# A change to a kernel

A Trainium2 kernel in Tile. Each change is traced through the code before it is run; then its result is given, and at the end why.

## The inputs

From the reference program:

~~~python
D_MODEL = 1024
BATCH = 1
SEQ = 512
DEPTH = 1
CHUNK = 64
SUB_CHUNK = 16
HG_DK = 128
HG_HEADS = D_MODEL // HG_DK
HG_DV = D_MODEL // HG_HEADS
HG_FD = HG_HEADS * HG_DK
HG_DI = HG_HEADS * HG_DV
LB_TAIL_LOGIT = 2.0
GM_BLOCK = 128
GM_WIDTH = D_MODEL
GM_GROUPS = 8
GM_CG = GM_WIDTH // GM_GROUPS
D_FF = -(-8 * D_MODEL // (3 * 256)) * 256
IN_WIDTH = 2 * HG_FD + 2 * HG_DI + 2 * GM_WIDTH + 2 * D_MODEL
IN_SPLITS = (HG_FD, 2 * HG_FD, 2 * HG_FD + HG_DI, 2 * HG_FD + 2 * HG_DI,
             2 * HG_FD + 2 * HG_DI + GM_WIDTH, 2 * HG_FD + 2 * HG_DI + 2 * GM_WIDTH,
             2 * HG_FD + 2 * HG_DI + 2 * GM_WIDTH + D_MODEL)
DEEPNORM_ALPHA = (2.0 * DEPTH) ** 0.25
DEEPNORM_BETA = (8.0 * DEPTH) ** -0.25
LN_EPS = 1e-5
RMS_EPS = 1e-6
kernel_name = "hybrid_hgrn2_gmlp_deepnorm_adaln_block"
_first_inputs = setup_inputs
_narrow_inputs = setup_inputs
~~~

The reference program's inputs, by name, type and shape:

~~~text
x: float32 [1, 512, 1024]
c: float32 [1, 1024]
w_ada: float32 [1, 1024, 6144]
b_ada: float32 [1, 6144]
w_in: float32 [1, 1024, 8192]
b_gate: float32 [1, 2, 1024]
hgrn_lb_logits: float32 [2, 1024]
hgrn_norm_w: float32 [1, 128]
w_proj_a: float32 [1, 1024, 1024]
gmlp_ln_w: float32 [1, 1024]
gmlp_ln_b: float32 [1, 1024]
gmlp_ws: float32 [1, 8, 128, 128]
gmlp_bs: float32 [1, 8, 128]
w_proj_b: float32 [1, 1024, 1024]
w_out: float32 [1, 1024, 1024]
ln1_w: float32 [1, 1024]
ln1_b: float32 [1, 1024]
w_ffn_in: float32 [1, 1024, 5632]
w_ffn_out: float32 [1, 2816, 1024]
ln2_w: float32 [1, 1024]
ln2_b: float32 [1, 1024]
~~~

## The kernel

This version passes the check below. Parts that the changes do not touch are left out, as marked.

~~~python
from contextlib import ExitStack
import concourse.bass as bass
import concourse.tile as tile
from concourse import mybir
from concourse.masks import make_identity
F32 = mybir.dt.float32
F32R = mybir.dt.float32r
U8 = mybir.dt.uint8
AF = mybir.ActivationFunctionType
OP = mybir.AluOpType
AX = mybir.AxisListType
PSUM = bass.MemoryType.PSUM
P = 128
T = 512
NT = T // P
D = 1024
KT = D // P
NH = 8
DFF = 2816
NF = DFF // P
ALPHA = 2.0 ** 0.25
LN_EPS = 1e-5
RMS_EPS = 1e-6
LNEXP = "natural_log_exp_and_others"
SUBS = [(0, 16), (16, 32), (48, 48), (96, 64)]
SK = 160
def f32(ap):
    return ap.bitcast(F32)
class Big:
    def __init__(self, pool, n, dtype, name, tag):
        self.u = []
        self.add(pool, n, dtype, name, tag)
    def add(self, pool, n, dtype, name, tag):
        for _ in range(n // 4):
            self.u.append(pool.tile([P, 4, 512], dtype, name=f"{name}{len(self.u)}", tag=tag))
    def __getitem__(self, j):
        return self.u[j // 4][:, j % 4, :]
def body(ctx, tc, x, c, w_ada, b_ada, w_in, b_gate, lb_logits, norm_w, w_proj_a, g_ln_w, g_ln_b,
# ... lines 39 to 41 left out
    w_ada, b_ada, w_in, b_gate, norm_w = w_ada[0], b_ada[0], w_in[0], b_gate[0], norm_w[0]
    w_proj_a, g_ln_w, g_ln_b, g_ws, g_bs = w_proj_a[0], g_ln_w[0], g_ln_b[0], g_ws[0], g_bs[0]
    w_proj_b, w_out, ln1_w, ln1_b = w_proj_b[0], w_out[0], ln1_w[0], ln1_b[0]
    w_ffn_in, w_ffn_out, ln2_w, ln2_b = w_ffn_in[0], w_ffn_out[0], ln2_w[0], ln2_b[0]
    V, A, G, PE = nc.vector, nc.scalar, nc.gpsimd, nc.tensor
    cst = ctx.enter_context(tc.tile_pool(name="cst", bufs=1))
    st4 = ctx.enter_context(tc.tile_pool(name="st4", bufs=1))
    sm = ctx.enter_context(tc.tile_pool(name="sm", bufs=4))
    wp = ctx.enter_context(tc.tile_pool(name="wp", bufs=2))
    ua = ctx.enter_context(tc.tile_pool(name="ua", bufs=12))
    es_t = ExitStack()
    tmp = {"s2": es_t.enter_context(tc.tile_pool(name="st2", bufs=3)), "s4": es_t.enter_context(tc.tile_pool(name="sr", bufs=1)),
           "ada": ("adaacc", "adalo")}
    acc = ctx.enter_context(tc.tile_pool(name="acc", bufs=4, space=PSUM))
    side = ctx.enter_context(tc.tile_pool(name="side", bufs=4, space=PSUM))
    ctx.enter_context(tc.manual_schedule(engines={mybir.EngineType.PE, mybir.EngineType.SP}))
    def acc_ps():
        return acc.tile([P, 512], F32, name="acc")
    def side_ps():
        return side.tile([P, 512], F32, name="sps")
    def s2(name="s2"):
        return tmp["s2"].tile([P, 512], F32, name=name, tag="s2")
    def s4(shape, name):
        return tmp["s4"].tile(shape, F32, name=name, tag="s4")
    def ada_tile(name, dtype, i):
        if tmp["ada"] is None:
            return tmp["s2"].tile([P, 512], dtype, name=name, tag="s2")
        return tmp["s4"].tile([P, 512], dtype, name=name, tag=tmp["ada"][i], bufs=2 - i)
    def bcast_rows(dst, src_row, n):
        nc.sync.dma_start(dst, bass.AP(tensor=src_row.tensor, offset=src_row.offset, ap=[[0, P], [1, n]]))
    clock = [0]
    queued = [0]
    pending = []
    def later(n, fn):
        queued[0] += 1
        pending.append((clock[0] + n, queued[0], fn))
    def tick():
        clock[0] += 1
        run_due()
    def run_due(everything=False):
        while True:
            due = [e for e in pending if everything or e[0] <= clock[0]]
            if not due:
                return
            e = min(due, key=lambda e: e[:2])
            pending.remove(e)
            e[2]()
    class Block:
        def __init__(self, srcs, nk=8, ncol=256, pool=None, gate=None):
            self.srcs, self.nk, self.ncol, self.pool, self.gate = srcs, nk, ncol, pool, gate
            self.raw = self.hl = None
        def view(self, t):
            return t[:, 0:self.nk * self.ncol].rearrange("p (k c) -> p k c", k=self.nk)
        def load(self, nk=None):
            if self.raw is not None:
                return
            self.raw = self.view(wp.tile([P, 2048], F32, name="raw", tag="raw"))
            o = 0
            for s in self.srcs:
                n = s.shape[1]
                for k in range(0, self.nk, nk or self.nk):
                    m = nk or self.nk
                    nc.sync.dma_start(self.raw[:, k:k + m, o:o + n], s[k * P:(k + m) * P, :].rearrange("(k p) c -> p k c", p=P))
                o += n
        def split_part(self, k, n, eng=V):
            if self.hl is None:
                self.load()
                if self.pool is None:
                    self.hl = [self.view(wp.tile([P, 2048], F32R, name=m, tag=m)) for m in ("whi", "wlo")]
                else:
                    self.hl = [self.view(p.tile([P, 2048], F32R, name="wu", tag="u")) for p in self.pool()]
            hi, lo = self.hl
            if self.gate is not None:
                V.tensor_tensor(self.raw[:, k:k + n, :], self.raw[:, k:k + n, :],
                                self.gate()[:, None, :].to_broadcast([P, n, self.ncol]), OP.mult)
            A.activation(hi[:, k:k + n, :], self.raw[:, k:k + n, :], AF.Copy)
            eng.tensor_tensor(lo[:, k:k + n, :], self.raw[:, k:k + n, :], f32(hi[:, k:k + n, :]), OP.subtract)
        def split(self):
            if self.hl is None:
                n = self.nk // 2
                for k in (0, n):
                    self.split_part(k, n)
    class Factor:
        def __init__(self, w, n):
            self.w, self.n = w, n
            self.hl = None
        LOADS = {1: "11", 5: "12", 2: "21", 6: "22"}
        SUMS = {5: ("11", "12"), 6: ("11", "22"), 7: ("12", "22"), 4: ("21", "11")}
        WHERE = {1: "11", 5: "11", 2: "21", 6: "11", 7: "12", 4: "21", 3: "22"}
        def load(self):
            q = self.LOADS.get(self.n)
            if q is None or q in self.w["raw"]:
                return
            t = (wp.tile([P, 2048], F32, name="raw", tag="raw") if q[1] == "1" else
                 ua.tile([P, 2048], F32, name="rawq", tag="u")).rearrange("p (k c) -> p k c", k=4)
            self.w["raw"][q] = t
            k, c = (int(i) - 1 for i in q)
            nc.sync.dma_start(t, self.w["src"][k * 512:(k + 1) * 512, c * 512:(c + 1) * 512].rearrange("(k p) c -> p k c", p=P))
        def split(self):
            if self.hl is not None:
                return
            self.load()
            raw = self.w["raw"]
            self.hl = [wp.tile([P, 2048], F32R, name=m, tag=m).rearrange("p (k c) -> p k c", k=4) for m in ("whi", "wlo")]
            src = raw[self.WHERE[self.n]]
            for k in (0, 2):
                ks = slice(k, k + 2)
                if self.n in self.SUMS:
                    a, b = self.SUMS[self.n]
                    V.tensor_tensor(raw[a][:, ks], raw[a][:, ks], raw[b][:, ks], OP.add)
                split_act(src[:, ks], self.hl[0][:, ks], self.hl[1][:, ks])
    FACTORS = (1, 5, 2, 6, 7, 4, 3)
    def factors(wd):
        w = {"src": wd, "raw": {}}
        return [Factor(w, n) for n in FACTORS]
    blocks = []
    bpos = [0]
    def get(lag=1):
        n = bpos[0]
        bpos[0] += 1
        blocks[n].split()
        def ahead():
            if n + 1 < len(blocks):
                blocks[n + 1].split()
            if n + 2 < len(blocks):
                blocks[n + 2].load()
        later(lag, ahead) if lag else ahead()
        return blocks[n].hl
    def mm3(ps, ah, al, bh, bl, start, stop):
        PE.matmul(ps, ah, bh, start=start, stop=False)
        PE.matmul(ps, ah, bl, start=False, stop=False)
        PE.matmul(ps, al, bh, start=False, stop=stop)
    def gemm_w(ps, w, cl, ah, al, t0=0, t1=T):
        for k in range(KT):
            mm3(ps[:, t0:t1], w[0][:, k, cl], w[1][:, k, cl], ah[k][:, t0:t1], al[k][:, t0:t1], k == 0, k == KT - 1)
            if k % 4 == 3:
                tick()
    def gemm_t(ps, w, tt, ah, al, k0=0, k1=KT):
        s = slice(tt * P, tt * P + P)
        for k in range(k0, k1):
            mm3(ps, ah[k][:, s], al[k][:, s], w[0][:, k, :], w[1][:, k, :], k == 0, k == KT - 1)
        if k1 == KT:
            tick()
    SEC = {n: i * D for i, n in enumerate(["q", "f", "i", "g", "u", "v", "ga", "gb"])}
    NL = 6
    def wcols(wd, c0, n):
        return wd[:, c0:c0 + n]
    for k in range(0, KT, 2):
        blocks.append(Block([w_in[k * P:(k + 2) * P, SEC["u"]:SEC["u"] + NL * P]], 2, NL * P))
    blocks.append(Block([wcols(w_in, SEC["u"] + NL * P, 256)]))
    blocks += [Block([wcols(w_in, SEC["v"] + q * 256, 256)]) for q in range(4)]
    blocks += [Block([wcols(w_in, SEC["gb"] + q * 256, 256)]) for q in range(4)]
    blocks += [Block([wcols(w_proj_b, q * 256, 256)]) for q in range(4)]
    blocks += factors(wcols(w_in, SEC["i"], D))
    fqg = [wcols(w_in, SEC[s] + h * P, P) for h in range(NH) for s in "fqg"]
    blocks += [Block(fqg[2 * i:2 * i + 2]) for i in range(12)]
    blocks += [Block([wcols(w_in, SEC["ga"] + q * 256, 256)]) for q in range(4)]
    blocks += [Block([wcols(w_proj_a, q * 256, 256)]) for q in range(4)]
    blocks += [Block([wcols(w_out, q * 256, 256)], gate=lambda q=q: gate1[:, q * 256:(q + 1) * 256], pool=(None if q == 1 else (lambda: (ub, ua)) if q == 3 else (lambda: (ub, ub)))) for q in range(4)]
    KB = [(0, 4), (4, 4), (8, 4), (20, 2), (12, 4), (16, 4)]
    ident = cst.tile([P, P], F32, name="ident")
    make_identity(nc, ident)
    one = s2("one")[:, 0:P]
    V.memset(one, 1.0)
    ones_r = cst.tile([P, P], F32R, name="ones")
    V.tensor_copy(ones_r, one)
    ones = f32(ones_r)
    mhalf = cst.tile([P, 4], F32, name="mhalf")
    V.memset(mhalf, -0.5)
    cond = cst.tile([P, 8], F32, name="cond")
    nc.scalar.dma_start(cond, c[0].rearrange("(a p) -> p a", p=P))
    A.activation(cond, cond, AF.Silu)
    par = cst.tile([P, P], F32, name="par")
    bmod = cst.tile([P, 8, 2], F32, name="bmod")
    bmod2 = cst.tile([P, 8, 2], F32, name="bmod2")
    mod1 = cst.tile([P, 8, 2], F32, name="mod1")
    mod2 = cst.tile([P, 8, 2], F32, name="mod2")
    hbg = cst.tile([P, 17], F32, name="hbg")
    hnw = hbg[:, 16:17]
    prow = s2("prow")[:, 0:P]
    V.memset(prow, 0.0)
    R_ADA, R_BG, R_LB, R_NW = 0, 48, 64, 80
    nc.scalar.dma_start(prow[R_ADA:R_ADA + 48, :], b_ada.rearrange("(a b) -> a b", b=P))
    nc.scalar.dma_start(prow[R_BG:R_BG + 16, :], b_gate.rearrange("g (a b) -> (g a) b", b=P))
    nc.scalar.dma_start(prow[R_LB:R_LB + 16, :], lb_logits.rearrange("g (a b) -> (g a) b", b=P))
    nc.scalar.dma_start(prow[R_NW:R_NW + 1, :], norm_w.rearrange("(a b) -> a b", b=P))
    xt = [ua.tile([P, 2, D], F32, name=f"x{i}", tag="u") for i in range(2)]
    def xtile(tt):
        return xt[tt // 2][:, tt % 2, :]
    def load_x(tts):
        for tt in tts:
            nc.sync.dma_start(xtile(tt), x[tt * P:(tt + 1) * P, :])
    load_x((0, 1))
    def ln_stats(xa):
        st = sm.tile([P, 2, 6], F32, name="bst")
        for i in range(2):
            V.bn_stats(st[:, i, :], xa[:, i * 512:(i + 1) * 512])
        return ln_fin(st)[1]
    def ln_fin(st):
        mv = sm.tile([P, 2], F32, name="mv")
        V.bn_aggr(mv, st)
        rn = sm.tile([P, 2], F32, name="rn")
        V.tensor_scalar(rn[:, 0:1], mv[:, 1:2], LN_EPS, None, op0=OP.add)
        G.tensor_tensor(rn[:, 0:1], rn[:, 0:1], mhalf[:, 0:1], OP.pow)
        V.scalar_tensor_tensor(rn[:, 1:2], mv[:, 0:1], -1.0, rn[:, 0:1], op0=OP.mult, op1=OP.mult)
        return mv, rn
    def affine(xa, mv, rn, wb):
        V.scalar_tensor_tensor(xa, xa, mv[:, 0:1], wb[:, 0, :], op0=OP.subtract, op1=OP.mult)
        V.scalar_tensor_tensor(xa, xa, rn[:, 0:1], wb[:, 1, :], op0=OP.mult, op1=OP.add)
    def normalise(dst, src, rn):
        A.activation(dst, src, AF.Identity, bias=rn[:, 1:2], scale=rn[:, 0:1])
    def ada_load(src):
        n = src.shape[1]
        raw = []
        for h in range(2):
            r = ua.tile([P, 4, 512], F32, name="ada", tag="u")
            for i in range(n):
                nc.sync.dma_start(r[:, :, i * 512 // n:(i + 1) * 512 // n],
                                  src[512 * h:512 * h + 512, i, :].rearrange("(k p) c -> p k c", p=P))
            raw.append(r)
        return raw
    def ada_acc(src, run=True):
        raw = ada_load(src)
        a = ada_tile("adaacc", F32, 0)
        def step(k, act=None):
            r = raw[k // 4][:, k % 4, :]
            if act is not None:
                A.activation(act, r, AF.Copy, scale=cond[:, k:k + 1])
            elif k:
                V.scalar_tensor_tensor(a, r, cond[:, k:k + 1], a, op0=OP.mult, op1=OP.add)
            else:
                V.tensor_scalar(a, r, cond[:, k:k + 1], None, op0=OP.mult)
        if not run:
            return a, step
        for k in range(8):
            step(k)
        return a, None
    def ada_cols(k, m, b, s0, run=True):
        src = w_ada[:, s0 * D:(s0 + 2) * D].rearrange("r (s c) -> r s c", s=2)[:, :, k * P:(k + 2) * P]
        a, step = ada_acc(src, run)
        def fin(parts=None, b=b, js=(0, 1)):
            ps = side_ps().rearrange("p (o c) -> p o c", c=P)
            parts = parts or [a]
            for o, (j, i) in enumerate((j, i) for j in js for i in range(2)):
                for n, s in enumerate(parts):
                    PE.matmul(ps[:, o, :], s[:, i * 256 + j * P:i * 256 + (j + 1) * P], ones, start=n == 0, stop=n == len(parts) - 1)
            ks = slice(k + js[0], k + js[-1] + 1)
            V.tensor_tensor(m[:, ks, :], ps[:, 0:2 * len(js), 0].rearrange("p (k s) -> p k s", s=2), b[:, ks, :], OP.add)
        return fin if run else (fin, step)
    def ada_row(s0, q, g):
        a, _ = ada_acc(w_ada[:, s0 * D + q * 512:s0 * D + (q + 1) * 512].rearrange("r (s c) -> r s c", s=1))
        hi = ada_tile("adahi", F32R, 0)
        lo = ada_tile("adalo", F32R, 1)
        split_act(a, hi, lo)
        def fin():
            ps = side_ps()
            PE.matmul(ps, ones_r, hi, start=True, stop=False)
            PE.matmul(ps, ones_r, lo, start=False, stop=True)
            V.tensor_tensor(g[:, q * 512:(q + 1) * 512], g[:, q * 512:(q + 1) * 512], ps, OP.add)
        return fin
    def split_act(src, hi, lo):
        A.activation(hi, src, AF.Copy)
        V.tensor_tensor(lo, src, f32(hi), OP.subtract)
    uh = Big(ua, 8, F32R, "uh", "u")
    ul = Big(ua, 8, F32R, "ul", "u")
    es_b = ExitStack()
    ub = es_b.enter_context(tc.tile_pool(name="ub", bufs=5))
    gu = Big(ub, 8, F32, "gu", "u")
    lacc = [acc_ps() if j < 4 else side_ps() for j in range(NL)]
    tps = {}
    def warm(n):
        for _ in range(n):
            PE.matmul(lacc[NL - 1][:, 0:P], ones, ones, start=True, stop=True)
    def x_transpose(k, idle=()):
        tps[k] = side_ps()
        for tt in range(NT):
            if idle:
                warm(idle[tt])
            PE.transpose(tps[k][:, tt * P:(tt + 1) * P], xtile(tt)[:, k * P:(k + 1) * P], ident)
    def modulate(k):
        uf = s2("uf")
        A.activation(uf, tps[k], AF.Identity, bias=mod1[:, k, 0:1], scale=mod1[:, k, 1:2])
        A.activation(uh[k], uf, AF.Copy)
        V.tensor_tensor(ul[k], uf, f32(uh[k]), OP.subtract)
    def lead(k, w, half):
        js = [(lacc[j], slice(j * P, (j + 1) * P)) for j in range(half * NL // 2, (half + 1) * NL // 2)]
        wh, wl = w[0][:, k % 2, :], w[1][:, k % 2, :]
        for ps, cl in js:
            PE.matmul(ps, wh[:, cl], uh[k], start=k == 0, stop=False)
            PE.matmul(ps, wl[:, cl], uh[k], start=False, stop=False)
        for ps, cl in js:
            PE.matmul(ps, wh[:, cl], ul[k], start=False, stop=k == KT - 1)
    with tc.manual_schedule(engines={mybir.EngineType.DVE, mybir.EngineType.Activation, mybir.EngineType.Pool}):
        sts, mvs, rns = {}, {}, {}
        def x_stats(tt):
            sts[tt] = sm.tile([P, 2, 6], F32, name="bst")
            mvs[tt] = sm.tile([P, 2], F32, name="mv")
            rns[tt] = sm.tile([P, 2], F32, name="rn")
            for i in range(2):
                V.bn_stats(sts[tt][:, i, :], xtile(tt)[:, i * 512:(i + 1) * 512])
            V.bn_aggr(mvs[tt], sts[tt])
            V.tensor_scalar(rns[tt][:, 0:1], mvs[tt][:, 1:2], LN_EPS, None, op0=OP.add)
            V.tensor_scalar(rns[tt][:, 1:2], mvs[tt][:, 0:1], -1.0, None, op0=OP.mult)
            G.tensor_tensor(rns[tt][:, 0:1], rns[tt][:, 0:1], mhalf[:, 0:1], OP.pow)
            G.tensor_tensor(rns[tt][:, 1:2], rns[tt][:, 1:2], rns[tt][:, 0:1], OP.mult)
        def x_norm(tt):
            normalise(xtile(tt), xtile(tt), rns[tt])
        load_x((2, 3))
        ada = [ada_cols(0, mod1, bmod, 0, False)]
        blocks[0].load(1)
        for i in range(1, 3):
            ada.append(ada_cols(2 * i, mod1, bmod, 0, False))
            if i < 2:
                blocks[i].load()
        pps = side_ps()
        PE.transpose(pps[:, 0:P], prow, ident)
        for tt in range(NT):
# ... lines 359 to 367 left out
        def steps(p, k0, k1):
            for k in range(k0, k1):
                ada[p][1](k)
        fin, step = ada[0]
        prod = [s2("prod") for _ in range(2)]
        for k in range(8):
            step(k, prod[k - 6] if k >= 6 else None)
        blocks[0].split_part(0, 1)
        blocks[0].split_part(1, 1, G)
        x_transpose(0, (8, 6, 2, 2))
        fin(prod, js=(0,))
# ... lines 379 to 386 left out
        for p in range(KT // 2):
            k, w, nxt = 2 * p, blocks[p].hl, blocks[p + 1]
            more = k + 2 < KT
            blocks[p + 2].load()
            if p == 0:
                ada.append(ada_cols(6, mod1, bmod, 0, False))
            lead(k, w, 0)
            if more:
# ... lines 395 to 414 left out
            if more:
                x_transpose(k + 3)
        bpos[0] = KT // 2
    for j in range(NL):
        A.activation(gu[j], lacc[j], AF.Gelu)
    gate1 = st4.tile([P, D], F32, name="gate1", tag="gate")
    ada_jobs = [lambda k=k: ada_cols(k, mod2, bmod2, 3) for k in range(0, 8, 2)]
    ada_jobs += [lambda q=q: ada_row(2, q, gate1) for q in range(2)]
    def ada_next():
        if ada_jobs:
            later(4, ada_jobs.pop(0)())
    def zw(n, evac, ah=None, al=None, j0=0):
        for j in range(j0, j0 + n, 2):
            w = get()
            for i in range(2):
                ps = acc_ps()
                gemm_w(ps, w, slice(i * P, (i + 1) * P), ah or uh, al or ul)
                evac(j + i, ps)
    def zt(evac):
        for q in range(4):
            w = get()
            ada_next()
            for h in range(2):
                ps = acc_ps().rearrange("p (a b) -> p a b", a=2)
                for t in range(2):
                    gemm_t(ps[:, t, :], w, 2 * h + t, uh, ul)
                evac(h, q, ps)
    lnp = ua.tile([P, 2, D], F32, name="glnp", tag="u")
    bcast_rows(lnp[:, 0, :], g_ln_w, D)
    bcast_rows(lnp[:, 1, :], g_ln_b, D)
    bw = ua.tile([P, 2, D], F32, name="bw", tag="u")
    bsb = bw[:, 0, :].rearrange("p (g t) -> p g t", g=8)
    wT = bw[:, 1, :].rearrange("p (g t) -> p g t", g=8)
    bcast_rows(bw[:, 0, :], g_bs.rearrange("g t -> (g t)"), D)
    wst = s4([P, 8, P], "wst")
    nc.sync.dma_start(wst, g_ws.rearrange("g t s -> t g s"))
    V.memset(wst[0:64, :, 64:128], 0.0)
    bcast_rows(gate1, b_ada[2 * D:3 * D], D)
    def w_transpose():
        for h in range(2):
            ps = side_ps()
            for g in range(4):
                PE.transpose(ps[:, g * P:(g + 1) * P], wst[:, 4 * h + g, :], ident)
            V.tensor_copy(wT[:, 4 * h:4 * h + 4, :], ps.rearrange("p (g t) -> p g t", g=4))
    zw(8 - NL, lambda j, ps: A.activation(gu[j], ps, AF.Gelu), j0=NL)
    later(8, w_transpose)
    gv = [ub.tile([P, 2, D], F32, name=f"gv{i}", tag="u") for i in range(2)]
    zt(lambda h, q, ps: A.activation(gv[h][:, :, q * 256:(q + 1) * 256], ps, AF.Gelu))
    for tt in range(NT):
        va = gv[tt // 2][:, tt % 2, :]
        bst = sm.tile([P, 2, 6], F32, name="bst")
        for i in range(2):
            V.bn_stats(bst[:, i, :], va[:, i * 512:(i + 1) * 512])
        mv, rn = ln_fin(bst)
        affine(va, mv, rn, lnp)
    gmh = Big(ua, 8, F32R, "gmh", "u")
    gml = Big(ua, 8, F32R, "gml", "u")
    def spatial(g):
        ps = side_ps()
        for n in range(NT):
            PE.matmul(ps[:, n * P:(n + 1) * P], gv[n // 2][:, n % 2, g * P:(g + 1) * P], wT[:, g, :], start=True, stop=True)
        sv = s2("sv")
        V.tensor_tensor(sv.rearrange("p (n t) -> p n t", n=NT), ps.rearrange("p (n t) -> p n t", n=NT),
                        bsb[:, g:g + 1, :].to_broadcast([P, NT, P]), OP.add)
        V.tensor_tensor(sv, sv, gu[g], OP.mult)
        split_act(sv, gmh[g], gml[g])
    for g in range(8):
        later(8 + g, lambda g=g: spatial(g))
    gb = Big(ua, 8, F32, "gb", "u")
    zw(8, lambda j, ps: A.activation(gb[j], ps, AF.Tanh, bias=hbg[:, 8 + j:9 + j], scale=0.5))
    def ev_b(j, ps):
        V.scalar_tensor_tensor(gb[j], gb[j], 1.0, ps, op0=OP.add, op1=OP.mult)
    mix = {}
    def quarter(ap, i, j):
        return ap.u[j][:, :, i * 256:(i + 1) * 256]
    def mixes(pool):
        uq = {}
        def whole(i):
            t = pool.tile([P, 8, 256], F32, name="uq", tag="u")
            for j in range(2):
                uq[i, j] = t[:, 4 * j:4 * j + 4]
                V.tensor_tensor(uq[i, j], f32(quarter(uh, i, j)), f32(quarter(ul, i, j)), OP.add)
        def part(n, src):
            t = pool.tile([P, 2, 4, 256], F32R, name="mix", tag="u")
            mix[n] = [t[:, 0], t[:, 1]]
            split_act(src, *mix[n])
        def first():
            whole(1)
            uq["s"] = s4([P, 4, 256], "mixs")
            V.tensor_tensor(uq["s"], uq[1, 0], uq[1, 1], OP.subtract)
            part(5, uq["s"])
        def second():
            whole(0)
            V.tensor_tensor(uq[1, 0], uq[0, 0], uq[1, 0], OP.subtract)
            part(7, uq[1, 0])
        def third():
            V.tensor_tensor(uq[0, 0], uq["s"], uq[0, 0], OP.subtract)
            part(6, uq[0, 0])
        def fourth():
            V.tensor_tensor(uq[0, 1], uq[0, 1], uq[0, 0], OP.add)
            part(3, uq[0, 1])
        return [first, second, third, fourth]
    def zt7(dst):
        for n, (i, j) in ((1, (0, 0)), (2, (0, 1)), (4, (1, 1))):
            mix[n] = [quarter(uh, i, j), quarter(ul, i, j)]
        ps = {}
        def out(i, j, t):
            return dst(2 * i + t)[:, j * 512:(j + 1) * 512]
        for n in FACTORS:
            w = get()
            home = {1: "z", 2: "z", 5: "y", 3: "y"}.get(n, "x")
            if n in (1, 5, 6):
                ps[home] = [side_ps() if home == "y" else acc_ps() for _ in range(2)]
            for t in range(2):
                o = ps[home][t]
                s = slice(t * P, (t + 1) * P)
                ah, al = mix[n]
                for k in range(4):
                    for a, b in ((ah, w[0]), (ah, w[1]), (al, w[0])):
                        PE.matmul(o, a[:, k, s], b[:, k, :], start=n in (1, 5, 6) and k == 0 and a is ah and b is w[0],
                                  stop=n in (2, 4, 3) and k == 3 and a is al, skip_group_check=True)
                if n == 1:
                    A.activation(out(1, 0, t), o, AF.Copy)
                elif n == 2:
                    A.activation(out(0, 0, t), o, AF.Copy)
                elif n == 6:
                    V.tensor_tensor(out(0, 1, t), o, out(1, 0, t), OP.add)
                elif n == 7:
                    V.tensor_tensor(out(1, 1, t), o, out(1, 0, t), OP.add)
                    V.tensor_tensor(out(1, 1, t), ps["y"][t], out(1, 1, t), OP.subtract)
                elif n == 4:
                    V.tensor_tensor(out(1, 0, t), o, out(1, 0, t), OP.add)
                elif n == 3:
                    V.tensor_tensor(out(0, 1, t), o, out(0, 1, t), OP.subtract)
                tick()
    steps4 = mixes(ub)
    for q in range(4):
        ada_next()
        steps4[q]()
        zw(2, ev_b, gmh, gml, 2 * q)
    mb = gb
    vi = [ua.tile([P, 2, D], F32, name=f"vi{i}", tag="u") for i in range(2)]
    zt7(lambda tt: vi[tt // 2][:, tt % 2, :])
    run_due(True)
    assert not ada_jobs
    V.tensor_scalar(gate1, gate1, 0.5, None, op0=OP.mult)
    es_b.close()
    es_b = ExitStack()
    ub = es_b.enter_context(tc.tile_pool(name="ubh", bufs=1))
    ogh = Big(ua, 8, F32R, "ogh", "u")
    ogl = Big(ua, 8, F32R, "ogl", "u")
    lbc = cst.tile([P, 4, 8], F32, name="lbc")
    l01 = cst.tile([P, 5, 8], F32, name="l01")
    la, lbb = par[:, R_LB:R_LB + 8], par[:, R_LB + 8:R_LB + 16]
    tc.keep_in_program_order(V.tensor_tensor(l01[:, 0, :], la, lbb, OP.max))
    V.tensor_tensor(l01[:, 1, :], la, l01[:, 0, :], OP.subtract)
    V.tensor_tensor(l01[:, 2, :], lbb, l01[:, 0, :], OP.subtract)
    tc.keep_in_program_order(A.activation(l01[:, 1:3, :], l01[:, 1:3, :], AF.Exp))
    V.tensor_tensor(l01[:, 3, :], l01[:, 1, :], l01[:, 2, :], OP.add)
# ... lines 574 to 578 left out
    seg = ub.tile([P, T], F32, name="seg")
    V.memset(seg, 1.0)
    V.memset(seg.rearrange("p (c t) -> p c t", t=64)[:, :, 0:1], 0.0)
    mask = ub.tile([P, SK], U8, name="mask")
    io = s2("io")[:, 0:64]
    pi = cst.tile([P, 8], F32, name="pi")
    tc.keep_in_program_order(G.iota(io, pattern=[[1, 64]], base=0, channel_multiplier=0, allow_small_or_imprecise_dtypes=True))
    tc.keep_in_program_order(G.iota(pi[:, 0:1], pattern=[[0, 1]], base=0, channel_multiplier=1, allow_small_or_imprecise_dtypes=True))
    G.tensor_scalar(pi[:, 1:2], pi[:, 0:1], 64.0, -64.0, op0=OP.is_ge, op1=OP.mult)
    G.tensor_tensor(pi[:, 1:2], pi[:, 0:1], pi[:, 1:2], OP.add)
# ... lines 589 to 594 left out
    pc = ub.tile([P, NT, 64], F32, name="pc")
    pf = ub.tile([P, NT, P], F32, name="pf")
    V.memset(pc, 0.0)
    V.memset(pf, 0.0)
    def chunks(ap, n=64):
        return ap.rearrange("p (c t) -> p c t", t=n)
    def pair(ap):
        return ap.rearrange("p (t s c) -> p t s c", s=2, c=64)
    hs = [dict() for _ in range(NH)]
    def ut(d, n, bufs=1, shape=(P, T)):
        d[n] = ub.tile(list(shape), F32, name=n, tag=n, bufs=bufs)
        return d[n]
    def forget(h, ps):
        d = hs[h]
        th = s2("th")
        A.activation(th, ps, AF.Tanh, scale=0.5)
        lf = ut(d, "lf")
        A.activation(lf, th, AF.Ln, bias=lbc[:, 1, h:h + 1], scale=lbc[:, 0, h:h + 1])
        k = ut(d, "k")
        V.tensor_scalar(k, th, lbc[:, 2, h:h + 1], lbc[:, 0, h:h + 1], op0=OP.mult, op1=OP.add)
        C = ut(d, "C")
        V.tensor_tensor_scan(C, seg, lf, 0.0, OP.mult, OP.add)
        Cc = chunks(C)
        ref = sm.tile([P, 32], F32, name="ref", tag="ref", bufs=2)
# ... lines 619 to 634 left out
        dec = sm.tile([P, 8], F32, name="dec", tag="dec", bufs=2)
        V.tensor_copy(dec, chunks(e2)[:, :, 63])
        d["dv"] = dv = dec.rearrange("p (t s) -> p t s", s=2)
        d["dd"] = dd = sm.tile([P, 4], F32, name="dd", tag="dd", bufs=2)
# ... lines 639 to 642 left out
    def query(h, ps):
        d = hs[h]
        q = s2("q")
        A.activation(q, ps, AF.Tanh, scale=0.5)
        V.scalar_tensor_tensor(q, q, 1.0, ps, op0=OP.add, op1=OP.mult)
        V.tensor_tensor(d["qs"], d["qs"], q, OP.mult)
        q3 = ut(d, "q3", 1, (P, NT, 3, 64))
        V.tensor_tensor(q3[:, :, 0::2, :], pair(d["e2"]), pair(q), OP.mult)
        V.tensor_tensor(q3[:, 1:, 1, :], q3[:, 1:, 2, :], d["dv"][:, 1:, 0:1].to_broadcast([P, 3, 64]), OP.mult)
    def ogate(h, ps):
        g = ut(hs[h], "g", 2)
        A.activation(g, ps, AF.Tanh, scale=0.5)
        V.scalar_tensor_tensor(g, g, 1.0, ps, op0=OP.add, op1=OP.mult)
# ... lines 656 to 673 left out
    def key_transpose(h):
        d = hs[h]
        ktp = side_ps().rearrange("p (t s) -> p t s", t=4)
        for t in range(3):
            PE.transpose(ktp[:, t, :], d["k3"][:, t, 1:3, :].rearrange("p a b -> p (a b)"), ident)
        d["kd"] = s2("kd").rearrange("p (t s) -> p t s", t=4)
        A.activation(d["kd"][:, 0:3, :], ktp[:, 0:3, :], AF.Copy)
    def score_transpose(h):
        d = hs[h]
        ptp = side_ps().rearrange("p (t s) -> p t s", t=4)
        for t in range(NT):
            PE.transpose(ptp[:, t, :], pf[:, t, :], ident)
        d["pt"] = ut(d, "pt").rearrange("p (t s) -> p t s", t=4)
        A.activation(d["pt"], ptp, AF.Copy)
    def vh(h, t):
        return vi[t // 2][:, t % 2, h * P:(h + 1) * P]
    def state(h):
        d = hs[h]
        ups = side_ps().rearrange("p (t s) -> p t s", t=4)
        S = ut(d, "S", 1, (P, 3, P))
        for t in range(3):
            PE.matmul(ups[:, t, :], d["kd"][:, t, :], vh(h, t), start=True, stop=True)
        V.tensor_copy(S[:, 0, :], ups[:, 0, :])
        for t in range(1, 3):
            V.scalar_tensor_tensor(S[:, t, :], S[:, t - 1, :], d["dd"][:, t:t + 1], ups[:, t, :], op0=OP.mult, op1=OP.add)
    def read(h):
        d = hs[h]
        ops = side_ps().rearrange("p (t s) -> p t s", t=4)
        for t in range(NT):
            PE.matmul(ops[:, t, :], d["pt"][:, t, :], vh(h, t), start=True, stop=t == 0)
            if t:
                PE.matmul(ops[:, t, :], d["q3"][:, t, 0:2, :].rearrange("p a b -> p (a b)"), d["S"][:, t - 1, :],
                          start=False, stop=True)
        sq = s2("sq")
        A.activation(sq, ops.rearrange("p t s -> p (t s)"), AF.Square)
        ss = sm.tile([P, 4], F32, name="ss", tag="ss", bufs=2)
# ... lines 710 to 712 left out
        d["on"] = ut(d, "on").rearrange("p (t s) -> p t s", t=4)
        V.tensor_tensor(d["on"], ops, ss[:, :, None].to_broadcast([P, 4, P]), OP.mult)
    def gated(h):
        d = hs[h]
        otp = side_ps()
        for t in range(NT):
            PE.transpose(otp[:, t * P:(t + 1) * P], d["on"][:, t, :], ident)
        V.scalar_tensor_tensor(d["g"], otp, hnw, d["g"], op0=OP.mult, op1=OP.mult)
        split_act(d["g"], ogh[h], ogl[h])
    LAGS = ((3, key_transpose), (4, scores), (4, state), (6, score_transpose), (8, read), (12, gated))
    w = None
    for i in range(3 * NH):
        h = i // 3
        if i % 2 == 0:
            w = get()
        ps = acc_ps()
        gemm_w(ps, w, slice((i % 2) * P, (i % 2 + 1) * P), uh, ul)
        (forget, query, ogate)[i % 3](h, ps)
        if i % 3 == 1:
            for n, fn in LAGS:
                later(n - (2 if n > 9 and h == NH - 1 else 0), lambda h=h, fn=fn: fn(h))
    def ev_ga(j, ps):
        A.activation(ga[j], ps, AF.Tanh, bias=hbg[:, j:j + 1], scale=0.5)
    ga = Big(ua, 4, F32, "ga", "u")
    zw(4, ev_ga)
    run_due(True)
    es_b.close()
    es_t.close()
    es_b = ExitStack()
    tmp.update(s2=es_b.enter_context(tc.tile_pool(name="ft2", bufs=6)), s4=es_b.enter_context(tc.tile_pool(name="ft4", bufs=1)), ada=None)
    ub = es_b.enter_context(tc.tile_pool(name="ubf", bufs=5))
    ga.add(ub, 4, F32, "ga", "u")
    zw(4, ev_ga, j0=4)
    mh = Big(ua, 8, F32R, "mh", "u")
    ml = Big(ua, 8, F32R, "ml", "u")
    def ev_a(j, ps):
        V.scalar_tensor_tensor(ga[j], ga[j], 1.0, ps, op0=OP.add, op1=OP.mult)
        V.tensor_tensor(ga[j], ga[j], mb[j], OP.add)
        split_act(ga[j], mh[j], ml[j])
    zw(8, ev_a, ogh, ogl)
    h1 = [ua.tile([P, 2, D], F32, name=f"h1{i}", tag="u") for i in range(2)]
    def h1t(tt):
        return h1[tt // 2][:, tt % 2, :]
    for tt in range(NT):
        nc.sync.dma_start(h1t(tt), x[tt * P:(tt + 1) * P, :])
    l1 = ua.tile([P, 2, D], F32, name="l1p", tag="u")
    bcast_rows(l1[:, 0, :], ln1_w, D)
    bcast_rows(l1[:, 1, :], ln1_b, D)
    wo = [get() for q in range(4)]
    NG = NF // 2
    raws = {}
    def ffn_load(*names):
        for n in names:
            g = int(n[1:])
            raws[n] = (wp.tile([P, 2048], F32, name="raw", tag="raw") if n[0] == "a" else
                       ua.tile([P, 2048], F32, name="rawu", tag="u")).rearrange("p (k c) -> p k c", k=8)
            c0 = g * 256 + (DFF if n[0] == "b" else 0)
            nc.sync.dma_start(raws[n], wcols(w_ffn_in, c0, 256).rearrange("(k p) c -> p k c", p=P))
    ffn_load("a1", "a0")
    ufh = [ua.tile([P, 8, 256], F32, name=f"ufh{i}", tag="u") for i in range(2)]
    left = {}
    def left_tile(pool, n):
        left[n] = pool.tile([P, 2, 4, 256], F32R, name=f"left{n}", tag="u")
    def left_split(n, src, ts):
        split_act(src, left[n][:, 0, :, ts], left[n][:, 1, :, ts])
    def ahead_of_weights():
        return tc.high_priority(offset=400)
    def modulate2(tt, un):
        with ahead_of_weights():
            modulate2_first(tt, un)
        modulate2_second(tt)
    def modulate2_first(tt, un):
        h, ts = tt // 2, slice(tt % 2 * P, (tt % 2 + 1) * P)
        for hf in range(2):
            tp = side_ps().rearrange("p (k t) -> p k t", k=4)
            for k in range(4):
                kk = 4 * hf + k
                PE.transpose(tp[:, k, :], un[:, kk * P:(kk + 1) * P], ident)
            for k in range(4):
                kk = 4 * hf + k
                dst = ufh[h][:, kk, ts]
                A.activation(dst, tp[:, k, :], AF.Identity, bias=mod2[:, kk, 0:1], scale=mod2[:, kk, 1:2])
            if not h:
                if tt == 0:
                    left_tile(ua, 1 + hf)
                left_split(1 + hf, ufh[0][:, 4 * hf:4 * hf + 4, ts], ts)
    def modulate2_second(tt):
# ... lines 800 to 825 left out
        for tt in range(2):
# ... lines 827 to 829 left out
    def pre_modulate(tt):
        ht = h1t(tt)
        with ahead_of_weights():
            uns[tt] = s4([P, D], "un")
            for hf in range(2):
                sl = slice(hf * 512, (hf + 1) * 512)
                normalise(uns[tt][:, sl], ht[:, sl], rn2[tt])
    for tt in range(NT):
        ht = h1t(tt)
        bst = sm.tile([P, 2, 6], F32, name="bst")
# ... lines 840 to 853 left out
        later(mlag[tt], lambda tt=tt: modulate2(tt, uns[tt]))
    t2s = {}
    def sums(g, which, eng):
        ra, rb = raws[f"a{g}"], raws[f"b{g}"]
        if which == 1:
            ins = eng.tensor_tensor(ra[:, 0:4], ra[:, 0:4], rb[:, 0:4], OP.add)
        elif which == 2:
            t2s[g] = s4([P, 4, 256], "t2")
            ins = eng.tensor_tensor(t2s[g], ra[:, 0:4], rb[:, 4:8], OP.add)
        elif which == 3:
            ins = eng.tensor_tensor(rb[:, 0:4], rb[:, 0:4], rb[:, 4:8], OP.add)
        else:
            ins = eng.tensor_tensor(ra[:, 4:8], ra[:, 4:8], t2s[g], OP.add)
    prods = {}
    nprod = [0]
    WHERE = {1: ("a", 0), 2: ("a", 4), 3: ("b", 4), 4: ("a", 4), 5: ("a", 0), 7: ("b", 0), 9: ("b", 0)}
    def wsplit(g, n):
        s = t2s[g] if n == 6 else raws[WHERE[n][0] + str(g)][:, WHERE[n][1]:WHERE[n][1] + 4]
        if n in (9, 3) and g == 0:
            t = ua.tile([P, 2, 4, 256], F32R, name="prod0", tag="u")
        else:
            t = wp.tile([P, 2, 4, 256], F32R, name="prod", tag=("whi", "wlo")[nprod[0] % 2])
            nprod[0] += 1
        split_act(s, t[:, 0], t[:, 1])
        prods[g, n] = t
    banks = {}
    def product(g, w, a, name, first, last, side):
        if first:
            banks[g, name] = (side_ps() if side else acc_ps()).rearrange("p (a t) -> p a t", a=2)
        ps = banks[g, name]
        for i in range(2):
            cl = slice(i * P, (i + 1) * P)
            for k in range(4):
                for wi, ai in ((0, 0), (1, 0), (0, 1)):
                    st = (i, k, wi, ai)
                    PE.matmul(ps[:, i, :], w[:, wi, k, cl], a[:, ai, k, :], start=first and st == (0, 0, 0, 0),
                              stop=last and st == (1, 3, 0, 1), skip_group_check=True)
            tick()
    hid = []
    part = {}
    def half(g, h):
        return hid[g // 2][:, g % 2 * 2:g % 2 * 2 + 2, h * 256:(h + 1) * 256]
    def wide(t):
        return t.rearrange("p (a t) -> p a t", a=2)
    def collect(g, n):
        d = part.setdefault(g, {})
        ps = {k: banks.get((g, k)) for k in "xyz"}
# ... lines 901 to 917 left out
        if n == 4:
            V.tensor_tensor(d["p1"], ps["x"], d["p1"], OP.add)
            A.activation(d["p1"], d["p1"], AF.Silu)
            if g % 2 == 0:
                hid.append(ua.tile([P, 4, 512], F32, name=f"hid{g // 2}", tag="u"))
# ... lines 923 to 926 left out
    PLAIN = {("a", 0, 0): (1, 1), ("a", 0, 1): (2, 2), ("b", 0, 0): (9, 1), ("b", 0, 1): (3, 2),
             ("a", 1, 0): (1, 8), ("a", 1, 1): (2, 4), ("b", 1, 0): (9, 8), ("b", 1, 1): (3, 4)}
    def plain(c, h, kh):
        n, m = PLAIN[c, h, kh]
        product(0, prods[0, n], left[m], c + str(h), kh == 0, kh == 1, c == "b")
        if c == "b" and kh == 1:
            sa = wide(s2("sa0"))
            A.activation(sa, banks[0, f"a{h}"], AF.Silu)
            if not hid:
                hid.append(ua.tile([P, 4, 512], F32, name="hid0", tag="u"))
            V.tensor_tensor(half(0, h), banks[0, f"b{h}"], sa, OP.mult)
# ... lines 938 to 962 left out
    HOME = {1: "z", 2: "z", 6: "x", 7: "x", 4: "x", 5: "y", 3: "y"}
# ... lines 964 to 972 left out
        product(g, prods.pop((g, n)), left[n], HOME[n], n in (1, 6, 5), n in (2, 4, 3), HOME[n] == "y")
# ... lines 974 to 980 left out
    gate2 = st4.tile([P, D], F32, name="gate2", tag="gate")
    bcast_rows(gate2, b_ada[5 * D:6 * D], D)
    hsp = {}
    def hid_split(j):
        n = min(4, NF - 4 * j)
        hsp[j] = [p.tile([P, 4, 512], F32R, name="hs", tag="u") for p in ((ub, ub) if j < 2 else (ua, ub) if j == 2 else (ua, ua))]
        for i in range(0, n, 2):
            split_act(hid[j][:, i:i + 2], hsp[j][0][:, i:i + 2], hsp[j][1][:, i:i + 2])
    stf = [sm.tile([P, 2, 6], F32, name=f"stf{tt}", bufs=1) for tt in range(NT)]
    def ffn_mm(ps, w, k0, n, tt, cl=slice(0, 512)):
        s = slice(tt * P, (tt + 1) * P)
        for k in range(n):
            kk = k0 + k
            uh_, ul_ = hsp[kk // 4]
            mm3(ps[:, cl], uh_[:, kk % 4, s], ul_[:, kk % 4, s], w[0][:, k, cl], w[1][:, k, cl], kk == 0, kk == KB[-1][0] + KB[-1][1] - 1)
# ... lines 996 to 1009 left out
    for hf in range(2):
        if hf:
            l2 = ua.tile([P, 2, D], F32, name="l2p", tag="u")
            bcast_rows(l2[:, 0, :], ln2_w, D)
            bcast_rows(l2[:, 1, :], ln2_b, D)
        ps = [acc_ps() for _ in range(NT)]
# ... lines 1016 to 1029 left out
        for tt in range(NT):
# ... lines 1031 to 1034 left out
_INS = ["x", "c", "w_ada", "b_ada", "w_in", "b_gate", "hgrn_lb_logits", "hgrn_norm_w", "w_proj_a",
        "gmlp_ln_w", "gmlp_ln_b", "gmlp_ws", "gmlp_bs", "w_proj_b", "w_out", "ln1_w", "ln1_b",
        "w_ffn_in", "w_ffn_out", "ln2_w", "ln2_b"]
_OUTS = [((1, 512, 1024), "float32")]
def kernel(**inputs):
# ... lines 1040 to 1044 left out
    for name in _INS:
        a = _np.ascontiguousarray(inputs[name])
        arrays[f"in_{name}_dram"] = a
        args.append(nc.dram_tensor(f"in_{name}_dram", a.shape, mybir.dt.from_np(a.dtype), kind="ExternalInput").ap())
    for i, (shape, dtype) in enumerate(_OUTS):
        dt = mybir.dt.from_np(_np.dtype(dtype))
        args.append(nc.dram_tensor(f"out_{i}_dram", shape, dt, kind="ExternalOutput").ap())
# ... lines 1052 to 1056 left out
~~~

## The check

Each version is built for the chip and then run in the instruction-level simulator with its race detector on. The run must end, and the outputs must be finite and agree with the reference within bounds. A version can fail by a data race, a semaphore race, a deadlock, NaN or inf, wrong values, a read of memory that it has not written, or a refusal by the build. The simulator fills memory that was never written with NaN and refuses most reads of bytes that still belong to an earlier tile. Tile gives a tile its slot at its first write; tiles of one tag take their slots in the order in which the code first writes them, while other ready work may be reordered; a deadlock over slots is found when the kernel is built.

## Change 1, to the kernel above

~~~diff
--- before.py
+++ after.py
@@ -150,7 +150,7 @@
                     a, b = self.SUMS[self.n]
                     V.tensor_tensor(raw[a][:, ks], raw[a][:, ks], raw[b][:, ks], OP.add)
                 split_act(src[:, ks], self.hl[0][:, ks], self.hl[1][:, ks])
-    FACTORS = (1, 5, 2, 6, 7, 4, 3)
+    FACTORS = (1, 2, 5, 6, 7, 4, 3)
     def factors(wd):
         w = {"src": wd, "raw": {}}
         return [Factor(w, n) for n in FACTORS]
@@ -189,7 +189,7 @@
     for k in range(0, KT, 2):
         blocks.append(Block([w_in[k * P:(k + 2) * P, SEC["u"]:SEC["u"] + NL * P]], 2, NL * P))
     blocks.append(Block([wcols(w_in, SEC["u"] + NL * P, 256)]))
-    blocks += [Block([wcols(w_in, SEC["v"] + q * 256, 256)]) for q in range(4)]
+    blocks += factors(wcols(w_in, SEC["v"], D))
     blocks += [Block([wcols(w_in, SEC["gb"] + q * 256, 256)]) for q in range(4)]
     blocks += [Block([wcols(w_proj_b, q * 256, 256)]) for q in range(4)]
     blocks += factors(wcols(w_in, SEC["i"], D))
@@ -251,6 +251,7 @@
     def normalise(dst, src, rn):
         A.activation(dst, src, AF.Identity, bias=rn[:, 1:2], scale=rn[:, 0:1])
     def ada_load(src):
+        ua = ada_pool[0]
         n = src.shape[1]
         raw = []
         for h in range(2):
@@ -302,6 +303,7 @@
     def split_act(src, hi, lo):
         A.activation(hi, src, AF.Copy)
         V.tensor_tensor(lo, src, f32(hi), OP.subtract)
+    ada_pool = [ua]
     uh = Big(ua, 8, F32R, "uh", "u")
     ul = Big(ua, 8, F32R, "ul", "u")
     es_b = ExitStack()
@@ -418,11 +420,11 @@
     for j in range(NL):
         A.activation(gu[j], lacc[j], AF.Gelu)
     gate1 = st4.tile([P, D], F32, name="gate1", tag="gate")
-    ada_jobs = [lambda k=k: ada_cols(k, mod2, bmod2, 3) for k in range(0, 8, 2)]
-    ada_jobs += [lambda q=q: ada_row(2, q, gate1) for q in range(2)]
+    ada_jobs = [lambda q=q: ada_row(2, q, gate1) for q in range(2)]
+    ada_jobs += [lambda k=k: ada_cols(k, mod2, bmod2, 3) for k in range(0, 8, 2)]
     def ada_next():
         if ada_jobs:
-            later(4, ada_jobs.pop(0)())
+            later(7, ada_jobs.pop(0)())
     def zw(n, evac, ah=None, al=None, j0=0):
         for j in range(j0, j0 + n, 2):
             w = get()
@@ -430,60 +432,6 @@
                 ps = acc_ps()
                 gemm_w(ps, w, slice(i * P, (i + 1) * P), ah or uh, al or ul)
                 evac(j + i, ps)
-    def zt(evac):
-        for q in range(4):
-            w = get()
-            ada_next()
-            for h in range(2):
-                ps = acc_ps().rearrange("p (a b) -> p a b", a=2)
-                for t in range(2):
-                    gemm_t(ps[:, t, :], w, 2 * h + t, uh, ul)
-                evac(h, q, ps)
-    lnp = ua.tile([P, 2, D], F32, name="glnp", tag="u")
-    bcast_rows(lnp[:, 0, :], g_ln_w, D)
-    bcast_rows(lnp[:, 1, :], g_ln_b, D)
-    bw = ua.tile([P, 2, D], F32, name="bw", tag="u")
-    bsb = bw[:, 0, :].rearrange("p (g t) -> p g t", g=8)
-    wT = bw[:, 1, :].rearrange("p (g t) -> p g t", g=8)
-    bcast_rows(bw[:, 0, :], g_bs.rearrange("g t -> (g t)"), D)
-    wst = s4([P, 8, P], "wst")
-    nc.sync.dma_start(wst, g_ws.rearrange("g t s -> t g s"))
-    V.memset(wst[0:64, :, 64:128], 0.0)
-    bcast_rows(gate1, b_ada[2 * D:3 * D], D)
-    def w_transpose():
-        for h in range(2):
-            ps = side_ps()
-            for g in range(4):
-                PE.transpose(ps[:, g * P:(g + 1) * P], wst[:, 4 * h + g, :], ident)
-            V.tensor_copy(wT[:, 4 * h:4 * h + 4, :], ps.rearrange("p (g t) -> p g t", g=4))
-    zw(8 - NL, lambda j, ps: A.activation(gu[j], ps, AF.Gelu), j0=NL)
-    later(8, w_transpose)
-    gv = [ub.tile([P, 2, D], F32, name=f"gv{i}", tag="u") for i in range(2)]
-    zt(lambda h, q, ps: A.activation(gv[h][:, :, q * 256:(q + 1) * 256], ps, AF.Gelu))
-    for tt in range(NT):
-        va = gv[tt // 2][:, tt % 2, :]
-        bst = sm.tile([P, 2, 6], F32, name="bst")
-        for i in range(2):
-            V.bn_stats(bst[:, i, :], va[:, i * 512:(i + 1) * 512])
-        mv, rn = ln_fin(bst)
-        affine(va, mv, rn, lnp)
-    gmh = Big(ua, 8, F32R, "gmh", "u")
-    gml = Big(ua, 8, F32R, "gml", "u")
-    def spatial(g):
-        ps = side_ps()
-        for n in range(NT):
-            PE.matmul(ps[:, n * P:(n + 1) * P], gv[n // 2][:, n % 2, g * P:(g + 1) * P], wT[:, g, :], start=True, stop=True)
-        sv = s2("sv")
-        V.tensor_tensor(sv.rearrange("p (n t) -> p n t", n=NT), ps.rearrange("p (n t) -> p n t", n=NT),
-                        bsb[:, g:g + 1, :].to_broadcast([P, NT, P]), OP.add)
-        V.tensor_tensor(sv, sv, gu[g], OP.mult)
-        split_act(sv, gmh[g], gml[g])
-    for g in range(8):
-        later(8 + g, lambda g=g: spatial(g))
-    gb = Big(ua, 8, F32, "gb", "u")
-    zw(8, lambda j, ps: A.activation(gb[j], ps, AF.Tanh, bias=hbg[:, 8 + j:9 + j], scale=0.5))
-    def ev_b(j, ps):
-        V.scalar_tensor_tensor(gb[j], gb[j], 1.0, ps, op0=OP.add, op1=OP.mult)
     mix = {}
     def quarter(ap, i, j):
         return ap.u[j][:, :, i * 256:(i + 1) * 256]
@@ -514,7 +462,7 @@
             V.tensor_tensor(uq[0, 1], uq[0, 1], uq[0, 0], OP.add)
             part(3, uq[0, 1])
         return [first, second, third, fourth]
-    def zt7(dst):
+    def zt7(dst, fn=None):
         for n, (i, j) in ((1, (0, 0)), (2, (0, 1)), (4, (1, 1))):
             mix[n] = [quarter(uh, i, j), quarter(ul, i, j)]
         ps = {}
@@ -533,30 +481,83 @@
                     for a, b in ((ah, w[0]), (ah, w[1]), (al, w[0])):
                         PE.matmul(o, a[:, k, s], b[:, k, :], start=n in (1, 5, 6) and k == 0 and a is ah and b is w[0],
                                   stop=n in (2, 4, 3) and k == 3 and a is al, skip_group_check=True)
+                done = None
                 if n == 1:
                     A.activation(out(1, 0, t), o, AF.Copy)
                 elif n == 2:
-                    A.activation(out(0, 0, t), o, AF.Copy)
+                    A.activation(out(0, 0, t), o, fn or AF.Copy)
                 elif n == 6:
                     V.tensor_tensor(out(0, 1, t), o, out(1, 0, t), OP.add)
                 elif n == 7:
-                    V.tensor_tensor(out(1, 1, t), o, out(1, 0, t), OP.add)
-                    V.tensor_tensor(out(1, 1, t), ps["y"][t], out(1, 1, t), OP.subtract)
+                    done = out(1, 1, t)
+                    V.tensor_tensor(done, o, out(1, 0, t), OP.add)
+                    V.tensor_tensor(done, ps["y"][t], done, OP.subtract)
                 elif n == 4:
-                    V.tensor_tensor(out(1, 0, t), o, out(1, 0, t), OP.add)
+                    done = out(1, 0, t)
+                    V.tensor_tensor(done, o, done, OP.add)
                 elif n == 3:
-                    V.tensor_tensor(out(0, 1, t), o, out(0, 1, t), OP.subtract)
+                    done = out(0, 1, t)
+                    V.tensor_tensor(done, o, done, OP.subtract)
+                if done is not None and fn:
+                    A.activation(done, done, fn)
                 tick()
+    lnp = ua.tile([P, 2, D], F32, name="glnp", tag="u")
+    bcast_rows(lnp[:, 0, :], g_ln_w, D)
+    bcast_rows(lnp[:, 1, :], g_ln_b, D)
+    bw = ua.tile([P, 2, D], F32, name="bw", tag="u")
+    bsb = bw[:, 0, :].rearrange("p (g t) -> p g t", g=8)
+    wT = bw[:, 1, :].rearrange("p (g t) -> p g t", g=8)
+    bcast_rows(bw[:, 0, :], g_bs.rearrange("g t -> (g t)"), D)
+    wst = s4([P, 8, P], "wst")
+    nc.sync.dma_start(wst, g_ws.rearrange("g t s -> t g s"))
+    V.memset(wst[0:64, :, 64:128], 0.0)
+    bcast_rows(gate1, b_ada[2 * D:3 * D], D)
+    def w_transpose():
+        for h in range(2):
+            ps = side_ps()
+            for g in range(4):
+                PE.transpose(ps[:, g * P:(g + 1) * P], wst[:, 4 * h + g, :], ident)
+            V.tensor_copy(wT[:, 4 * h:4 * h + 4, :], ps.rearrange("p (g t) -> p g t", g=4))
+    zw(8 - NL, lambda j, ps: A.activation(gu[j], ps, AF.Gelu), j0=NL)
+    w_transpose()
+    for fn in mixes(ua):
+        fn()
+    gv = [ub.tile([P, 2, D], F32, name=f"gv{i}", tag="u") for i in range(2)]
+    zt7(lambda tt: gv[tt // 2][:, tt % 2, :], AF.Gelu)
+    for tt in (2, 3, 0, 1):
+        va = gv[tt // 2][:, tt % 2, :]
+        bst = sm.tile([P, 2, 6], F32, name="bst")
+        for i in range(2):
+            V.bn_stats(bst[:, i, :], va[:, i * 512:(i + 1) * 512])
+        mv, rn = ln_fin(bst)
+        affine(va, mv, rn, lnp)
+    gmh = Big(ua, 8, F32R, "gmh", "u")
+    gml = Big(ua, 8, F32R, "gml", "u")
+    def spatial(g):
+        ps = side_ps()
+        for n in range(NT):
+            PE.matmul(ps[:, n * P:(n + 1) * P], gv[n // 2][:, n % 2, g * P:(g + 1) * P], wT[:, g, :], start=True, stop=True)
+        sv = s2("sv")
+        V.tensor_tensor(sv.rearrange("p (n t) -> p n t", n=NT), ps.rearrange("p (n t) -> p n t", n=NT),
+                        bsb[:, g:g + 1, :].to_broadcast([P, NT, P]), OP.add)
+        V.tensor_tensor(sv, sv, gu[g], OP.mult)
+        split_act(sv, gmh[g], gml[g])
+    for g in range(8):
+        later(8 + g, lambda g=g: spatial(g))
+    gb = Big(ua, 8, F32, "gb", "u")
+    zw(8, lambda j, ps: A.activation(gb[j], ps, AF.Tanh, bias=hbg[:, 8 + j:9 + j], scale=0.5))
+    def ev_b(j, ps):
+        V.scalar_tensor_tensor(gb[j], gb[j], 1.0, ps, op0=OP.add, op1=OP.mult)
     steps4 = mixes(ub)
     for q in range(4):
-        ada_next()
+        if q % 2 == 0:
+            ada_next()
+        zw(2, ev_b, gmh, gml, 2 * q)
         steps4[q]()
-        zw(2, ev_b, gmh, gml, 2 * q)
     mb = gb
     vi = [ua.tile([P, 2, D], F32, name=f"vi{i}", tag="u") for i in range(2)]
     zt7(lambda tt: vi[tt // 2][:, tt % 2, :])
     run_due(True)
-    assert not ada_jobs
     V.tensor_scalar(gate1, gate1, 0.5, None, op0=OP.mult)
     es_b.close()
     es_b = ExitStack()
@@ -742,14 +743,21 @@
     tmp.update(s2=es_b.enter_context(tc.tile_pool(name="ft2", bufs=6)), s4=es_b.enter_context(tc.tile_pool(name="ft4", bufs=1)), ada=None)
     ub = es_b.enter_context(tc.tile_pool(name="ubf", bufs=5))
     ga.add(ub, 4, F32, "ga", "u")
-    zw(4, ev_ga, j0=4)
+    ada_pool[0] = ub
+    for q in range(2):
+        ada_next()
+        zw(2, ev_ga, j0=4 + 2 * q)
     mh = Big(ua, 8, F32R, "mh", "u")
     ml = Big(ua, 8, F32R, "ml", "u")
     def ev_a(j, ps):
         V.scalar_tensor_tensor(ga[j], ga[j], 1.0, ps, op0=OP.add, op1=OP.mult)
         V.tensor_tensor(ga[j], ga[j], mb[j], OP.add)
         split_act(ga[j], mh[j], ml[j])
-    zw(8, ev_a, ogh, ogl)
+    for q in range(4):
+        ada_next()
+        zw(2, ev_a, ogh, ogl, 2 * q)
+    assert not ada_jobs
+    ada_pool[0] = ua
     h1 = [ua.tile([P, 2, D], F32, name=f"h1{i}", tag="u") for i in range(2)]
     def h1t(tt):
         return h1[tt // 2][:, tt % 2, :]
~~~

### Trace

1. Hunks in the diff's order.
- `FACTORS` becomes (1, 2, 5, 6, 7, 4, 3): the order of `Factor` blocks, and of products in both `zt7` calls.
- The four v blocks become seven factors: `wp` tags raw/whi/wlo, plus `rawq` in `ua`.
- `ada_load` takes its pool from `ada_pool[0]`, first `ua`.
- `ada_jobs`: rows first, columns after; lag 7 instead of 4.
- `zt` goes; the gMLP code moves below `zt7`; `w_transpose()` is called at once; `mixes(ua)` runs before the first `zt7`.
- `zt7` gains `fn` and `done`.
- The normalisation order is (2, 3, 0, 1); `steps4[q]` follows its `zw`; `ada_next` only at q = 0, 2.
- The remaining ada jobs move into the ga and proj_a loops, with `ubf` tiles; the assert moves.

2. Does the new factor order break the in-place sums? Raw states: 1 splits raw11. 2 splits raw21, untouched yet, since only 4 writes it. 5 makes raw11 += raw12. 6 makes raw11 += raw22. 7 makes raw12 += raw22. 4 makes raw21 += raw11. 3 splits raw22, which nothing writes. Product 2 needed raw21 before 4, and 5, 6, 7 and 4 keep their relative order. Every operand value is therefore the same as in the old order.

3. Do the accumulation groups survive? `z` starts at 1 and stops at 2. `y` starts at 5, continues at 3. `x` starts at 6, continues through 7 and 4. Each home has its own pair of banks: z two `acc`, y two `side`, x two `acc`. The start flag falls on the first matmul of each bank only, and that is what the Trainium skill's PSUM page asks of an accumulation group. At n = 1, `A.activation(out(1, 0, t), o, AF.Copy)` reads z before n = 2 adds to it; Tile orders that read before the write. Banks: at most 4 acc and 2 side, of 4 and 4.

4. Is `fn` applied too early anywhere? out(1,0) holds product 1 raw and is read at 6 and 7; Gelu reaches it only at 4, through `done`. out(0,1) is written at 6 and gets Gelu after the subtraction at 3. out(1,1) is final at 7. out(0,0) is final at 2 and takes `fn or AF.Copy`. Each quarter gets Gelu exactly once. The DVE operations keep one PSUM input (`o` or `ps["y"][t]`), with the other in SBUF, so the skill's limit of one PSUM tensor input is kept. `done` is in `gv`, in SBUF, which ScalarE may read and write in place.

5. Block counts: indices 0 to 3 lead, 4 the rest of u, 5 to 11 factors v, 12 to 15 gb, 16 to 19 proj_b, 20 to 26 factors i. Lead p = 3 calls `blocks[5].load()`, now a `Factor`; its `load` takes no argument and none is given. `nxt` reaches index 4 at most, still a `Block`. Then `zw(2, …)` takes 4, `zt7` takes 5 to 11, `zw(8)` takes 12 to 15, and steps take 16 to 19. Each getter meets the right shape. Lines 395 to 414 are left out and are not judged.

6. `wp` raw, two slots: raw11 is loaded at p = 3; raw21 at the ahead of get 4, taking the slot of block 4, already split. Both stay until factor 4 (index 10), split in the ahead of get 9. Block 12 loads in the ahead of get 10, after factor 4's reads are traced. The order 1, 2 now loads the two raws consecutively, and no third raw tile is requested between. No cycle there.

7. `ua`, 12 slots, before and in the first `zt7`. Live: uh 2, ul 2, lnp 1, bw 1 = 6. `mixes(ua)`: uq1 7, mix5 8, uq0 9, mix7 10, mix6 11, mix3 12 at most. uq1's last reader is `part(7, …)`, uq0's is `part(3, …)`. So 10 remain, and rawq12 (ahead of get 5) and rawq22 (ahead of get 6) bring 12. SP is in program order: rawq12 may wait on VectorE and ScalarE work, but that depends on nothing later on SP. The lead's ada and x tiles have had their readers by then.

8. After it: gb 2, gmh 2, gml 2 take slots of the four mixes, the two rawq tiles and lnp, all with readers traced earlier. During `steps4`: uh/ul 4, gb 2, gm 4 = 10, and one ada job adds 2, total 12; bw ended with spatial(7), lnp with `affine`. Spatials are due at ticks 8 to 15 of the 16 that `zw(8)` gives, so all are traced before proj_b. The second row job takes the first's slots after its eight VectorE steps. In the second `zt7`, gm's matmuls precede rawq and vi: 4 + 2 + 2 + 2 = 10.

9. The `s4` tag has one slot, shared by `wst` and `mixs`. Does the earlier `mixs` collide with a live `wst`? Formerly the transpose lagged 8 ticks; now `w_transpose()` stands before `for fn in mixes(ua)`, so wst's last reader is traced before mixs is first written. Both are 4096 bytes per partition. The second `mixs` follows the first's last use in `third`. Closed.

10. `ub`, five slots: gu 2 and gv 2 first; after the spatials these end. `steps4` then needs uq1, mix5, uq0, mix7, mix6 = 5, and mix3 takes uq1's slot, free after part 7. `mix` is a shared dictionary: its second entries are set after the first `zt7` has looked its own up, and `fourth` runs before the second `zt7`. Values read are uh and ul, unaltered.

11. Row jobs: q = 0 uses adaacc twice, adalo once; fin is due 7 ticks later, and q = 0, 1 give 8 ticks. At q = 2, hi1 and lo1 find fin0 already traced. fin1 falls within q = 2, 3. `gate1` is complete before the halving, with `run_due(True)` between. Its broadcast load precedes both.

12. Column jobs now run with `tmp["ada"]` None, so `a` is an `ft2` tile, tag s2, six slots, four jobs. Raw tiles in `ubf`: job 0 takes 2, ga 1, job 1 takes 2 = 5; job 2 reuses job 0's after its VectorE reads. Six `ada_next` chances for four jobs, so the assert holds. The last fin is due 7 ticks after proj_a q = 1, inside q = 2; `mod2` is thus written before `modulate2` is traced. w_out q = 0 splits into two `ub` tiles in the ahead of the last proj_a get, when the ada raws are read out; `ua` gets no ada tile there. `ada_pool` is assigned before the first call and read at call time.

13. Space: no pool gains bufs or a larger tag; removed names (`zt`) have no printed user left. The changed normalisation order only permutes independent rows: each has its own bst, mv and rn, four deep.

14. Weighing: no step ended in a fault. The riskiest access is the set of six `mixes(ua)` tiles plus two `rawq` tiles in twelve slots; it closes because `part(7, uq[1, 0])` and `part(3, uq[0, 1])` end uq1 and uq0 before rawq needs them. What remains open is the left-out lead code and the rounding of a second seven-product form in v, whose hi/lo splits are the same as for i. The forecast is that the version builds, runs and agrees with the reference.

Verdict before the run: it passes the check (chance of passing: 88 in 100).

### Result

The version passed the check.

## Why change 1 passed

A near version deadlocked:

~~~text
DeadlockException: Deadlock detected!
Tile mixs_643 (needed by I-644, InstTensorTensor from kernel.py::452) is waiting for a slot of tag 's4' of pool 'sr' (bufs=1); all of that tag's slots are held by wst_576.
If the tiles on a line above must be live at the same time, raise bufs= for their tag or give some of them another tag.
  line 1060, in kernel: with tile.TileContext(nc) as tc, ExitStack() as ctx:
~~~

From that version to this one:

~~~diff
--- before.py
+++ after.py
@@ -520,5 +520,5 @@
             V.tensor_copy(wT[:, 4 * h:4 * h + 4, :], ps.rearrange("p (g t) -> p g t", g=4))
     zw(8 - NL, lambda j, ps: A.activation(gu[j], ps, AF.Gelu), j0=NL)
-    later(8, w_transpose)
+    w_transpose()
     for fn in mixes(ua):
         fn()
~~~

Two tiles share the one-slot tag `s4` of pool `sr` (`bufs=1`): `wst`, and the `mixs` tile that `first()` makes in `mixes`. The change brings them close together by calling `mixes(ua)` just before the new first `zt7`. The bare `w_transpose()` ahead of `for fn in mixes(ua)` keeps this right: the last reads of `wst`, its eight `PE.transpose` calls, are then traced before `mixs` is first written.

The near version had `later(8, w_transpose)` there. Each factor in `zt7` ticks twice, so the transposes were traced only after four factors, 1, 2, 5 and 6. The PE is scheduled in program order, and factor 5 multiplies `mix[5]`, which is split from `mixs`. So `mixs` waited for `wst`, `wst` for its transposes, and those stood behind factor 5's matmuls on the PE.

The message names the tag, pool, waiting tile and holder (`wst_576`). The PE part of the cycle is read from the code. The deciding rule, from the check's text and the message, is that a one-slot tag passes on only after the earlier tile's release.

In the old kernel `later(8, w_transpose)` was harmless: `mixs` was first written in the `steps4` loop, after `zt` and `zw(8, …)` had ticked well past 8.

On a chip. No chip run of this version is shown, and a pass in the simulator leaves that open.

The trace in hindsight. The forecast was right. Step 9 decided it: it names the single `s4` slot, the former lag of 8 ticks and the `w_transpose()` that now stands first, and both tiles do come to 4096 bytes per partition. 

Step 14 names the twelve `ua` slots as the riskiest access; the near run broke at `s4` instead, which step 9 had closed without tracing what the lag would have done on the PE.

The pass settles, for the check only, the slot counts of steps 6, 7, 8, 10 and 12 and the rounding left open in step 14. Step 5 set aside the left-out lead lines, and the close of step 7 on the lead's `ada` tiles rests partly on them.

When a change moves a block that writes a one-slot tag nearer to that tag's earlier tile, check that the earlier tile's last reader, deferred calls included, is not traced behind in-order PE work that needs the new tile.
